# A change to a kernel

A Trainium2 kernel in raw Bass. Each change is traced through the code before it is run; then its result is given, and at the end why.

## The inputs

From the reference program:

~~~python
D_MODEL = 1024
BATCH = 1
SEQ = 512
DEPTH = 2
GRID_W = 64
CTX_LEN = 256
EPS = 1e-6
CONV_K = 3
DN_HEADS = 4
DN_DK = 128
DN_DV = 128
DN_DIRS = 2
DN_CHUNK = 64
ATT_HEADS = 8
ATT_KV_HEADS = 2
ATT_HD = 64
ATT_GROUPS = ATT_HEADS // ATT_KV_HEADS
Q_BLOCK = 128
ROPE_THETA = 10000.0
ROPE_AXIS_DIM = ATT_HD // 2
SC_DIM = D_MODEL
D_FF = 2816
N_EVEN = (DEPTH + 1) // 2
N_ODD = DEPTH // 2
DN_K_W = DN_HEADS * DN_DK
DN_V_W = DN_HEADS * DN_DV
DN_SCAL_W = DN_DIRS * DN_HEADS
ATT_Q_W = ATT_HEADS * ATT_HD
ATT_KV_W = ATT_KV_HEADS * ATT_HD
OFF_DN_K = 0
OFF_DN_V = OFF_DN_K + DN_K_W
OFF_DN_ALPHA = OFF_DN_V + DN_V_W
OFF_DN_BETA = OFF_DN_ALPHA + DN_SCAL_W
OFF_ATT_K = OFF_DN_BETA + DN_SCAL_W
OFF_ATT_V = OFF_ATT_K + ATT_KV_W
KV_COLS = OFF_ATT_V + ATT_KV_W
QO_DN_Q = 0
QO_DN_G = QO_DN_Q + DN_K_W
QO_ATT_Q = QO_DN_G + DN_V_W
Q_COLS = QO_ATT_Q + ATT_Q_W
PROJ_COLS = KV_COLS + Q_COLS
MIX_W = DN_V_W + ATT_Q_W
kernel_name = 'hybrid_deltanet_gqa_shortconv_dit_trunk'
~~~

The reference program's inputs, by name, type and shape:

~~~text
x: float32 [1, 512, 1024]
c: float32 [1, 1024]
ctx: float32 [1, 256, 1024]
c_ctx: float32 [1024]
mod_w: float32 [2, 1024, 6144]
mod_b: float32 [2, 6144]
norm_mix_pre: float32 [2, 1024]
norm_mix_post: float32 [2, 1024]
norm_ffn_pre: float32 [2, 1024]
norm_ffn_post: float32 [2, 1024]
hyb_w_in: float32 [1, 1024, 2832]
hyb_w_out: float32 [1, 1024, 1024]
dn_conv_w: float32 [1, 3, 1536]
dn_a_log: float32 [1, 2, 4]
dn_dt_bias: float32 [1, 2, 4]
dn_out_norm: float32 [1, 128]
att_q_norm: float32 [1, 64]
att_k_norm: float32 [1, 64]
sc_w_in: float32 [1, 1024, 3072]
sc_conv_w: float32 [1, 3, 1024]
sc_w_out: float32 [1, 1024, 1024]
ffn_w_up: float32 [2, 1024, 5632]
ffn_conv_w: float32 [2, 3, 2816]
ffn_w_down: float32 [2, 2816, 1024]
~~~

## The kernel

This version passes the check below. Parts that the changes do not touch are left out, as marked.

~~~python
import numpy as np
from contextlib import ExitStack
import concourse.bass as bass
from concourse import mybir
F32 = mybir.dt.float32
F32R = mybir.dt.float32r
ALU = mybir.AluOpType
ACT = mybir.ActivationFunctionType
AX = mybir.AxisListType
P = 128
D_MODEL, SEQ, CTX = 1024, 512, 256
ALL = CTX + SEQ
EPS = 1e-6
KC = D_MODEL // P
# ... lines 15 to 20 left out
NT = ALL // P
NTC = CTX // P
NL = NT - NTC
LEVELS = 7
CHUNK_ORDER = [[0, 1, 2, 3, 4, 5], [1, 0, 5, 4, 3, 2]]
MODS = 6 * KC
C_ID, C_ONE, C_TRI, C_STRICT, C_LVL, C_BLK = 0, 1, 2, 4, 6, 6 + 2 * LEVELS
# ... lines 28 to 33 left out
UW = 256
U_HYB, U_WOUT, U_UP0, U_DOWN0 = 0, 12, 16, 38
U_SCIN, U_SCOUT, U_UP1, U_DOWN1 = 50, 62, 66, 88
MSLOTS = 6
# ... lines 38 to 40 left out
def hybrid_trunk(nc, A, out):
    ctx = ExitStack()
    with ctx:
        base = [(nc.sbuf_base + 31) // 32 * 32]
        end = nc.sbuf_usable_end
        def place(name, cols, dt=F32, at=None):
            off = base[0] if at is None else at
            t = nc.alloc_sbuf_tensor_at(name, [P, cols], dt, offset=off)
            if at is None:
                base[0] += (cols * 4 + 31) // 32 * 32
            assert off + cols * 4 <= end, (name, off + cols * 4, end)
            return t
        def view(tile, pat, **k):
            return tile[:, :].rearrange(pat, **k)
        const = view(place("const", NCONST * P), "p (k n) -> p k n", n=P)
        x = view(place("x", KC * SEQ), "p (c t) -> p c t", t=SEQ)
        vec = view(place("vec", 5 * P), "p (k n) -> p k n", n=P)
        modv = view(place("modv", 2 * MODS * 2), "p (l m w) -> p l m w", l=2, w=2)
        cvec = view(place("cvec", KC * 2), "p (k w) -> p k w", w=2)
        pre_w = view(place("pre_w", 5 * KC), "p (k c) -> p k c", c=KC)
        post_w = view(place("post_w", 4 * KC), "p (k c) -> p k c", c=KC)
        eps = place("eps", 1)
        odev = place("head_dev", HEADS * NL)
        dev = place("norm_dev", 9 * NL)
        ring_at = base[0]
        raw = [place(f"w_raw{i}", KC * UW) for i in range(2)]
        whi = [place(f"w_hi{i}", KC * UW, F32R) for i in range(2)]
        wlo = [place(f"w_lo{i}", KC * UW, F32R) for i in range(2)]
        tmp_at = base[0]
        tmp = [place(f"tmp{i}", SEQ) for i in range(4)]
        R = base[0]
        K = 1024
        def region(name, cols, at, dt=F32):
            return place(name, cols, dt, R + int(at * K))
        h_hi = view(region("h_hi", KC * SEQ, 88, F32R), "p (c t) -> p c t", t=SEQ)
        h_lo = view(region("h_lo", KC * SEQ, 104, F32R), "p (c t) -> p c t", t=SEQ)
        qy, qz, qx = ([region(f"sum_{n}{i}", SEQ, 104 + 4 * k + 2 * i) for i in range(2)] for k, n in enumerate("yzx"))
        acc_y, acc_z = (region(f"sum_acc_{n}", SEQ, 116 + 2 * k) for k, n in enumerate("yz"))
# ... lines 79 to 85 left out
        cv = view(region("cv", KC * SEQ, 32), "p (c t) -> p c t", t=SEQ)
        xin = view(region("xin", NL * D_MODEL, 0), "p (n c) -> p n c", c=D_MODEL)
        cin = view(region("cin", NTC * D_MODEL, 16), "p (n c) -> p n c", c=D_MODEL)
        vrow = view(region("vrow", 5 * P, 24), "p (k n) -> p k n", n=P)
        ctmp = [region(f"ctmp{i}", CTX, 48 + i) for i in range(4)]
        mraw_a = [place(f"mod_raw_a{i}", 16 * P, F32, a0) for i, a0 in
                  enumerate([ring_at + KC * UW * 4 * j for j in range(2, 6)] + [R + j * K for j in (32, 40, 96, 104)])]
# ... lines 93 to 98 stand in the diff
        kT = view(region("kT", HEADS * ALL, 0), "p (h t) -> p h t", t=ALL)
        qT = view(region("qT", HEADS * SEQ, 12), "p (h t) -> p h t", t=SEQ)
        vT = view(region("vT", HEADS * ALL, 20), "p (h t) -> p h t", t=ALL)
        gT = view(region("gT", HEADS * SEQ, 32), "p (h t) -> p h t", t=SEQ)
        aq = view(region("aq", HEADS * SEQ, 40), "p (h t) -> p h t", t=SEQ)
        ak = region("ak", ALL, 48)
        av = region("av", ALL, 51)
# ... lines 106 to 112 left out
        smallv = view(region("dn_small", 8 * NT * 8, 69), "p (k n c) -> p k n c", k=8, c=8)
        abt = view(region("abt", NT * 16, 70.5), "p (n c) -> p n c", c=16)
# ... lines 115 to 117 left out
        for d in range(2):
            t, free = {}, list(spots[d])
            for n in ("tu", "zs", "bl", "ta", "tb", "qg", "kbvn", "bv", "kd", "nw"):
                a0 = free.pop(0)
# ... lines 122 to 125 left out
                v = region(f"dn_{n}{d}", w, a0)
                t[n] = view(v, "p (h t) -> p h t", t=P)
            DT.append(t)
        PTh = [view(region(f"PTh{i}", NT * SEQ, a0, F32R), "p (n t) -> p n t", t=SEQ) for i, a0 in enumerate((88, 57))]
        PTl = [view(region(f"PTl{i}", NT * SEQ, a0, F32R), "p (n t) -> p n t", t=SEQ) for i, a0 in enumerate((100, 69))]
        prob = [region(f"prob{i}", ALL, a0) for i, a0 in enumerate((81, 84, 54))]
        stat = region("att_stat", 4 * 32, 112)
        Vh = view(region("Vh", NT * P, 114, F32R), "p (n t) -> p n t", t=P)
        Vl = view(region("Vl", NT * P, 117, F32R), "p (n t) -> p n t", t=P)
# ... lines 135 to 138 left out
        def sem(name):
            if name not in sems:
                sems[name] = ctx.enter_context(nc.semaphore(name))
            return sems[name]
        def rep(eng, n, body, peel=0):
            for i in range(peel):
                body(i)
            if n - peel > 1:
                with eng.Fori(peel, n) as i:
                    body(i)
            elif n > peel:
                body(peel)
# ... lines 151 to 170 stand in the diff
        def rawcount(u, s):
            if isinstance(u, int):
                return sum(16 * (3 if 12 <= v < 16 else 4 if v in (10, 11) else 1) for v in range(s, u + 1, 2))
            return 8 * (u - s) + 16 + 112
        C = lambda k, n=1: const[:, k:k + n, :].rearrange("p k n -> p (k n)")
        ident, ones = C(C_ID), C(C_ONE)
        rv = [view(t, "p (k n) -> p k n", n=UW) for t in raw]
        wh = [view(t, "p (k n) -> p k n", n=UW) for t in whi]
        wl = [view(t, "p (k n) -> p k n", n=UW) for t in wlo]
# ... lines 180 to 196 left out
        def bc(a, n):
            return a.unsqueeze(2).to_broadcast([a.shape[0], a.shape[1], n])
        def bh(a, n):
            return a.unsqueeze(1).to_broadcast([a.shape[0], n, a.shape[1]])
        EVENTS = [(u, stream, r) for u in range(U_WOUT) for stream in (("ctx", "lat") if u < 6 else ("lat",))
                  for r in range(1 if u == 5 else 2)]
        EV = {(u, stream): n + 1 for n, (u, stream, r) in enumerate(EVENTS)}
        EV_LAT = [n + 1 for n, (u, stream, r) in enumerate(EVENTS) if stream == "lat"]
        LAT_BANK = {e[::2]: n % 4 for n, e in enumerate(e for e in EVENTS if e[1] == "lat")}
# ... lines 206 to 223 left out
        def item_col(e, j):
            return e * NT + j if e < 4 else 4 * NT + (e - 4) * NL + j if e < 8 else 4 * (NT + NL) + 2 * (NL * (e - 8) + j)
        item_cols = [slice(0, 4 * NT), slice(4 * NT, 4 * (NT + NL)), slice(4 * (NT + NL), 4 * (NT + NL) + 8 * NL + 2 * NT)]
# ... lines 227 to 235 left out
        def _(sp):
            w_in = A["hyb_w_in"][0].rearrange("(k p) n -> p k n", p=P)
            w_out = A["hyb_w_out"][0]
            sc_in = A["sc_w_in"][0].rearrange("(k p) n -> p k n", p=P)
            sc_out = A["sc_w_out"][0].rearrange("(k p) n -> p k n", p=P)
            up = [A["ffn_w_up"][f].rearrange("(k p) n -> p k n", p=P) for f in range(2)]
            down = [A["ffn_w_down"][f].rearrange("(k p) n -> p k n", p=P) for f in range(2)]
# ... lines 243 to 255 stand in the diff
                if k == 4:
                    sp.dma_start(cin[:, :, :], A["ctx"][0].rearrange("(n p) c -> p n c", p=P)).then_inc(sem("ctx_in"), 16)
                    sp.dma_start(xin[:, :, :], A["x"][0].rearrange("(n p) c -> p n c", p=P)).then_inc(sem("x_in"), 16)
                sp.dma_start(mraw_a[k][:, :], A["mod_w"][0][k * P:(k + 1) * P, 0:16 * P]).then_inc(sem(MOD_IN[k]), 16)
            for u in range(2):
                sp.dma_start(rv[u][:, :, :], w_in[:, :, u * UW:(u + 1) * UW]).then_inc(sem(f"w_raw{u}"), 16)
            sp.dma_start(const[:, 2:, :].rearrange("p k n -> p (k n)"), A["const"][:, 2 * P:]).then_inc(sem("const_rest"), 16)
            sp.dma_start(alog[:, 0:8], A["dn_a_log"][0].rearrange("d h -> (d h)").unsqueeze(0).to_broadcast([P, 8])).then_inc(sem("gate_in"), 16)
            sp.dma_start(alog[:, 8:16], A["dn_dt_bias"][0].rearrange("d h -> (d h)").unsqueeze(0).to_broadcast([P, 8])).then_inc(sem("gate_in"), 16)
            for u in range(2, 12):
                s = u % 2
                if u == 4:
                    sp.wait_ge(sem("h"), 2 * KC)
                raw_free(u)
                if u < 4:
                    sp.dma_start(rv[s][:, :, :], w_in[:, :, u * UW:(u + 1) * UW]).then_inc(sem(f"w_raw{s}"), 16)
                elif u == 4:
                    sp.dma_start(rv[s][:, :, :], w_in[:, :, O_AK:O_AK + UW]).then_inc(sem(f"w_raw{s}"), 16)
                elif u == 5:
                    sp.dma_start(rv[s][:, :, 0:P], w_in[:, :, O_ALPHA:O_ALPHA + P]).then_inc(sem(f"w_raw{s}"), 16)
                elif u < 8:
                    sp.dma_start(rv[s][:, :, :], w_in[:, :, O_Q + (u - 6) * UW:O_Q + (u - 5) * UW]).then_inc(sem(f"w_raw{s}"), 16)
                elif u < 10:
                    sp.dma_start(rv[s][:, :, :], w_in[:, :, O_G + (u - 8) * UW:O_G + (u - 7) * UW]).then_inc(sem(f"w_raw{s}"), 16)
                else:
                    for r in range(2):
# ... lines 282 to 287 stand in the diff
                cols = slice(q * UW, (q + 1) * UW)
                sp.dma_start(rv[s][:, 0:4, :], w_out[0:512, cols].rearrange("(k p) n -> p k n", p=P)).then_inc(sem(f"w_raw{s}"), 16)
                for a in range(2):
                    part = w_out[512 + 256 * a:768 + 256 * a, cols]
                    sp.dma_start(rv[s][HD * a:HD * (a + 1), 4:8, :], part.rearrange("(t p) n -> p t n", p=HD)).then_inc(sem(f"w_raw{s}"), 16)
# ... lines 293 to 299 stand in the diff
            load_wout(13)
            load_wout(14)
            load_wout(15)
            def ffn_loads(f, U_UP, U_DOWN):
                def upb(i):
                    for part in range(2):
                        u = 2 * i + (U_UP + part)
                        raw_free(u)
                        o = i * UW
                        sp.dma_start(rv[part][:, :, :], up[f][:, :, bass.ds(o + part * D_FF, UW)]).then_inc(sem(f"w_raw{part}"), 16)
                rep(sp, FC // 2, upb)
                def downb(i):
                    for q in range(6):
# ... lines 313 to 315 left out
                        o = i * (2 * UW) + (q // 3) * UW
                        sp.dma_start(rv[q % 2][:, 0:nk, :], down[f][:, k0:k0 + nk, bass.ds(o, UW)]).then_inc(sem(f"w_raw{q % 2}"), 16)
                rep(sp, 2, downb)
            ffn_loads(0, U_UP0, U_DOWN0)
            def cxb(i):
                for part in range(2):
                    raw_free(2 * i + (U_SCIN + part))
                    sp.dma_start(rv[part][:, :, :], sc_in[:, :, bass.ds(i * UW + (1 + part) * D_MODEL, UW)]).then_inc(sem(f"w_raw{part}"), 16)
            rep(sp, 4, cxb)
            def sqb(src, U0):
                def body(i):
                    for s in range(2):
                        raw_free(2 * i + (U0 + s))
                        sp.dma_start(rv[s][:, :, :], src[:, :, bass.ds(i * (2 * UW) + s * UW, UW)]).then_inc(sem(f"w_raw{s}"), 16)
                rep(sp, 2, body)
# ... lines 331 to 333 left out
            for n in range(NL):
                sp.wait_ge(sem("out_ev"), n + 1)
                sp.dma_start(out[0, n * P:(n + 1) * P, :], xT[:, n, :]).then_inc(sem("stored"), 16)
            sp.wait_ge(sem("stored"), 16 * NL)
        @block.tensor
        def _(pe):
# ... lines 340 to 347 left out
            def mm3_first(banks, s, xh, xl, h_count, names, shared=False):
                for k in range(KC):
                    pe.wait_ge(sem("h"), h_count + k + 1)
                    for r, b in enumerate(banks):
                        hi, lo = (w[s][:, k, r * P:(r + 1) * P] for w in (wh, wl))
                        own = r == 0 or not shared
                        mm(b, hi, xh[:, k, :], start=k == 0 and own, stop=False)
                        mm(b, hi, xl[:, k, :], start=False, stop=False)
                        i = mm(b, lo, xh[:, k, :], start=False, stop=k == KC - 1 and (r == 1 or not shared))
                        if k == KC - 1 and names[r]:
# ... lines 358 to 363 stand in the diff
                           start=first and j == 0, stop=last and j == n // P - 1)
                return i
            def rows(idx, n, b):
                pe.wait_ge(sem("rstd"), idx + 1)
                for j in range(n // P):
                    i = mm(bank(b, P, j * P), dev[:, NL * idx + j:NL * idx + j + 1].to_broadcast([P, P]), ident,
# ... lines 370 to 375 left out
            def mod_rows(k):
                if k != 3 and k != 5:
                    pe.wait_ge(sem(MOD_IN[k]), 16 * MOD_IN.count(MOD_IN[k]))
                for n in range(4):
                    i = mm(bank(n)[0:2], cvec[:, k, :], mraw_a[k][:, n * SEQ:(n + 1) * SEQ], start=k == 0, stop=k == KC - 1)
# ... lines 381 to 385 left out
            pe.wait_ge(sem("cvec"), 2)
# ... lines 387 to 412 left out
            for k, r in enumerate(V_ROWS):
# ... lines 414 to 441 left out
            for u in range(1, U_WOUT):
# ... lines 443 to 449 left out
                    for r in range(tiles):
                        i = mm3(bank(4 + u % 2, CTX, r * CTX), lambda w, k: cols(w, k, r), KC, hc_hi, hc_lo, s)
                    i.then_inc(sem("ctx_tile" if u < 5 else "tile"), 1)
                for r in range(tiles):
                    if lat >= 4:
                        pe.wait_ge(sem("ev"), cnt(EV_LAT[lat - 4]))
# ... lines 456 to 461 stand in the diff
                    pe.wait_ge(sem("ev"), EV[5, "lat"])
                    for n in range(NT):
                        i = tr(bank(4, 16, 16 * n), ab[0:16, n * P:(n + 1) * P], const[0:16, C_ID, 0:16])
                    i.then_inc(sem("abT"), 1)
                if u == 10:
                    pe.wait_ge(sem("const_rest"), 16)
                    pe.wait_ge(sem("g"), 1)
                    gm = smallv[:, 0].rearrange("p n c -> p (n c)")
                    for j, w in enumerate((C(C_TRI), C(C_TRI + 1), ones)):
                        i = mm(bank(5, 8 * NT, 64 * j), w, gm, start=True, stop=True)
# ... lines 472 to 489 left out
                               ident, start=True, stop=True)
                i.then_inc(sem("nrow"), 1)
            pe.wait_ge(sem("ev"), len(EVENTS))
            for e in ITEM_GROUPS[2]:
                if e < 12:
                    item_rows(e - 8)
# ... lines 496 to 506 stand in the diff
                    if s:
                        pe.wait_ge(sem("vn"), k - 1)
                    for h in range(HEADS):
                        i = mm(bank(3 * d, P, h * P), smallv[:, 0, n, 4 * d + h:4 * d + h + 1].to_broadcast([P, P]),
                               C(C_TRI + d), start=True, stop=True)
                    i.then_inc(sem("gc"), 1)
            pe.wait_ge(sem("dn_ready"), 1)
            gate_rows(0)
            for s in range(NT):
# ... lines 516 to 545 left out
                for l in range(LEVELS):
                    for d in range(2):
                        T, q = DT[d], (s * LEVELS + l) * 2 + d
                        if l == 0:
                            continue
                        pe.wait_ge(sem("Bl"), q + 1)
                        pe.wait_ge(sem("T"), q - 1)
# ... lines 553 to 559 stand in the diff
                            pe.wait_ge(sem("Bl"), q + 1)
                            pe.wait_ge(sem("TU0"), 2 * s + d + 1)
                            if CHUNK_ORDER[d][s] >= NTC:
                                pe.wait_ge(sem("egr"), 2 * s + d - 3)
                            pe.wait_ge(sem("bv"), 2 * s + d + 1)
                            for h in range(HEADS):
                                i = mm(bank(b0 + 1, P, h * P), T["bl"][:, h, :], T["tu"][:, h, :], start=True, stop=True)
# ... lines 567 to 576 left out
                        if l == LEVELS - 1:
# ... lines 578 to 583 left out
                for d in range(2):
                    T, k = DT[d], 2 * s + d
                    pe.wait_ge(sem("T"), (s + 1) * LEVELS * 2 - 1 + d)
# ... lines 587 to 597 left out
                if s < NT - 1:
                    gate_rows(s + 1)
                for d in range(2):
                    T, k, n = DT[d], 2 * s + d, CHUNK_ORDER[d][s]
                    pe.wait_ge(sem("vn"), k + 1)
                    if n >= NTC:
                        pe.wait_ge(sem("intra"), cnt(k - 3))
                        pe.wait_ge(sem("qg"), cnt(k - 3))
                        for h in range(HEADS):
                            mm(bank(3 * d + 1, P, h * P), S[d][:, h, :], T["qg"][:, h, :], start=True, stop=False)
                            i = mm(bank(3 * d + 1, P, h * P), T["kbvn"][:, h, :], T["tb"][:, h, :], start=False, stop=True)
                        i.then_inc(sem("o"), 1)
# ... lines 610 to 617 stand in the diff
            i.then_inc(sem("Vatr"), 1)
            for h in range(HEADS):
                pe.wait_ge(sem("osq"), h + 1)
                for j in range(NL):
                    i = mm(bank(6, 1, NL * (9 + h) + j), tmp[h][:, j * P:(j + 1) * P], ones[:, 0:1], start=True, stop=True)
            i.then_inc(sem("ost"), 1)
            pe.wait_ge(sem("orc"), 1)
# ... lines 625 to 630 left out
            def turn(i):
                pe.wait_ge(sem("Pn"), 2 * i + 2)
                pe.wait_ge(sem("PT"), i)
                for n in range(NT):
                    j = tr(bank(4 + n // 4, P, P * (n % 4)), prob[i % 3][:, n * P:(n + 1) * P], ident)
                j.then_inc(sem("Ptr"), 1)
            def values(hh, part):
                if part == 0:
# ... lines 639 to 642 left out
                for n in (2 * part, 2 * part + 1):
                    mm(b, Vh[:, n, :], PTh[hh % 2][:, n, :], start=n == 0, stop=False)
                    mm(b, Vh[:, n, :], PTl[hh % 2][:, n, :], start=False, stop=False)
                    j = mm(b, Vl[:, n, :], PTh[hh % 2][:, n, :], start=False, stop=n == NT - 1)
                if part == 2:
# ... lines 648 to 650 left out
            for i in range(A_HEADS * NQ + NQ + 1):
                if i < A_HEADS * NQ:
                    hh, qt = divmod(i, NQ)
# ... lines 654 to 663 left out
                mod_columns(mod_block(i, 3))
            tcol = lambda r: (lambda w, k: w[slot[0]][:, k, r * P:(r + 1) * P])
            slot = [0]
            def first_pair(b0, U, h_count, b_warm, lag=3):
                def k_tile(part, k):
                    for r in range(2):
                        b, hi, lo = bank(b0 + 2 * part + r), *(w[part][:, k, r * P:(r + 1) * P] for w in (wh, wl))
# ... lines 671 to 676 left out
                for k in range(KC):
                    pe.wait_ge(sem("h"), h_count + k + 1)
                    k_tile(0, k)
                    if k < lag:
                        warm(b_warm, 1)
                    if k == lag:
                        pe.wait_ge(sem("w_lo"), U + 2)
                    if k >= lag:
                        k_tile(1, k - lag)
                for k in range(KC - lag, KC):
                    k_tile(1, k)
            def sum_of(src, j, q, first=False, last=False):
                for n in range(NL):
                    i = mm(bank(sum_bank(j, q), 1, NL * q + n), src[:, n * P:(n + 1) * P], ones[:, 0:1],
# ... lines 691 to 708 left out
            def last_tile(j, dst, cols, nk, xh, xl, s, k0=0, first=True, hook=None):
                def part(a, b):
# ... lines 711 to 716 left out
                part(0, nk - 2)
# ... lines 718 to 722 left out
                return part(nk - 2, nk)
# ... lines 724 to 726 left out
            def out_units(u0, j, ready, count):
                b0 = out_base(j)
                for u in range(4):
                    s = u % 2
                    slot[0] = s
# ... lines 732 to 755 left out
            def turn_tile(src, n_done):
# ... lines 757 to 759 left out
                for n in range(NL):
                    i = tr(bank(spare(3), P, n * P), src[:, n * P:(n + 1) * P], ident)
# ... lines 762 to 767 left out
            def ffn(f, U_UP, U_DOWN):
                j = 2 * f + 1
                def up_pair(i, par, j0, first=False):
# ... lines 771 to 774 left out
                    for part in range(2):
                        slot[0] = part
                        pe.wait_ge(sem("w_lo"), 2 * i + (U_UP + 2 * j0 + part + 1))
                        for r in range(2):
                            pe.wait_ge(sem(("g" if part else "c3") + "_free"), cnt(2 * i + (FC * f + 2 * j0 + r - 3)))
                            mm3(bank(b0 + 2 * part + r), tcol(r), KC, h_hi, h_lo, part).then_inc(sem("tile"), 1)
# ... lines 781 to 787 left out
                for i in range(2):
                    for q in range(6):
                        slot[0] = q % 2
# ... lines 791 to 826 left out
            out_units(U_WOUT, 0, "mix0", lambda k: HEADS + k + 1 if k >= HEADS else HEADS)
# ... lines 828 to 830 left out
            def cx(i, par, j0):
# ... lines 832 to 835 left out
                for part in range(2):
                    slot[0] = part
                    pe.wait_ge(sem("w_lo"), 2 * i + (U_SCIN + 2 * j0 + part + 1))
                    for r in range(2):
                        pe.wait_ge(sem("scu" if part else "scc"), cnt(2 * i + (2 * j0 + r - 3)))
                        mm3(bank(b0 + 2 * part + r), tcol(r), KC, h_hi, h_lo, part).then_inc(sem("tile"), 1)
# ... lines 842 to 846 left out
            def gate_b(i):
                for s in range(2):
                    slot[0] = s
# ... lines 850 to 860 left out
        def _(act):
# ... lines 862 to 865 left out
            def first_squares(idx, src, n, waits):
                for c in range(KC):
# ... lines 868 to 870 left out
                    nc.scalar.activation((tmp if idx else ctmp)[c % 2][:, 0:n], src(c), ACT.Square).then_inc(sem("sq"), 1)
# ... lines 872 to 884 left out
            for w in range(2):
                nc.scalar.activation(cvec[:, :, w], bank(6, KC, P + KC * w), ACT.Silu).then_inc(sem("cvec"), 1)
            rows = lambda a: a.rearrange("l (c p) -> (l c) p", p=P)
            for k, r, a in ((0, V_MIXPRE, rows(A["norm_mix_pre"])), (0, V_MIXPOST, rows(A["norm_mix_post"])),
                            (0, V_FFNPRE, rows(A["norm_ffn_pre"])), (0, V_FFNPOST, rows(A["norm_ffn_post"])),
                            (0, V_DNOUT, A["dn_out_norm"]), (0, V_SCCONV, rows(A["sc_conv_w"][0])),
                            (1, 0, rows(A["mod_b"])), (2, 0, rows(A["dn_conv_w"][0])),
                            (3, 0, rows(A["ffn_conv_w"][0])), (4, 0, rows(A["ffn_conv_w"][1]))):
                act.dma_start(vrow[r:r + a.shape[0], k, :], a).then_inc(sem("vec_in"), 16)
            for half in range(2):
                act.dma_start(vrow[V_QN:V_QN + 1, 0, half * HD:(half + 1) * HD], A["att_q_norm"]).then_inc(sem("vec_in"), 16)
                act.dma_start(vrow[V_KN:V_KN + 1, 0, half * HD:(half + 1) * HD], A["att_k_norm"]).then_inc(sem("vec_in"), 16)
# ... lines 897 to 902 left out
            mod_copy(2)
            mod_copy(3)
            split_hi(1, 1)
            h_high(0, hc_hi, CTX, lambda c: modv[:, 0, c, 1:2])
            h_high(1, h_hi, SEQ, lambda c: modv[:, 0, c, 0:1])
            def products(slot):
# ... lines 909 to 914 stand in the diff
                    act.wait_ge(sem("nst"), e - 1)
                nc.scalar.activation(sqt[e % 2][:, 0:n], t, ACT.Square).then_inc(sem("nsq"), 1)
            def group_sd(g):
                act.wait_ge(sem("nst"), ITEM_GROUPS[g][-1] + 1)
                nc.scalar.activation(nsm[:, item_cols[g]], bank(ITEM_BANK[g])[:, item_cols[g]], ACT.Sqrt,
                                     scale=1.0 / HD if g == 2 else 1.0, bias=eps[:, :]).then_inc(sem("nsd"), 1)
            dnw = lambda k, j: vec[:, 2, 12 * k + j:12 * k + j + 1]
            for u in range(U_WOUT):
                act.wait_ge(sem("tile"), 2 * u + 2)
                if u + 2 < U_WOUT:
# ... lines 925 to 953 left out
                    group_sd(0)
                for e in ITEMS_IN.get(u, ()):
                    if e < 4:
                        act.wait_ge(sem("cvs"), 8)
                    elif e < 8:
                        act.wait_ge(sem("cvs"), N_CONV)
# ... lines 960 to 970 stand in the diff
            def start_chunk(s):
                for d in range(2):
                    k, T = 2 * s + d, DT[d]
                    act.wait_ge(sem("dA"), 2 * k + 2)
                    nc.scalar.activation(T["ta"][:, :, :], T["ta"][:, :, :], ACT.Exp).then_inc(sem("EA"), 1)
                for d in range(2):
# ... lines 977 to 981 left out
            for s in range(NT):
                for d in range(2):
                    k, n, T = 2 * s + d, CHUNK_ORDER[d][s], DT[d]
                    if n >= NTC:
                        act.wait_ge(sem("dB"), 2 * cnt(k - 3))
                        nc.scalar.activation(T["tb"][:, :, :], T["tb"][:, :, :], ACT.Exp).then_inc(sem("EB"), 1)
                        nc.scalar.activation(T["qg"][:, :, :].rearrange("p h t -> p (h t)"), bank(3 * d), ACT.Exp).then_inc(sem("egr"), 1)
                for l in range(LEVELS):
                    for d in range(2 if l else 0):
# ... lines 991 to 999 stand in the diff
                    nc.scalar.activation(T["nw"][:, :, :].rearrange("p h t -> p (h t)"), bank(3 * d + 2), ACT.Copy, scale=-1.0).then_inc(sem("nW"), 1)
                for d in range(2):
                    T, k = DT[d], 2 * s + d
                    act.wait_ge(sem("vnp"), k + 1)
                    nc.scalar.activation(T["kbvn"][:, :, :].rearrange("p h t -> p (h t)"), bank(3 * d), ACT.Copy).then_inc(sem("vn"), 1)
                if s < NT - 1:
# ... lines 1006 to 1018 left out
            def turn_hi(i):
                hh, qt = divmod(i, NQ)
# ... lines 1021 to 1029 left out
            for i in range(A_HEADS * NQ + NQ + 2):
# ... lines 1031 to 1039 left out
                for j in mod_block(i, 0):
                    act.wait_ge(sem(f"mod_in{j % MSLOTS}"), landed(j))
                    products(mraw_c[j % MSLOTS])
                if i == A_HEADS * NQ:
                    act.wait_ge(sem("mod_done"), 2 * PAIRS)
                    split_hi(U_WOUT, 0)
                    split_hi(U_WOUT + 1, 1)
# ... lines 1047 to 1117 left out
            y_units(U_WOUT, 0)
# ... lines 1119 to 1122 left out
            def cx(i, par, j0):
                tl = lambda r: 2 * i + (2 * j0 + r)
                for part in range(2):
                    act.wait_ge(sem("tile"), 4 * i + (2 * (U_SCIN + 2 * j0 + part) + 2))
                    split_hi(2 * i + (U_SCIN + 2 * j0 + part + 2), part)
                    for r in range(2):
                        if part == 0:
# ... lines 1130 to 1152 left out
        def _(dve):
# ... lines 1154 to 1182 left out
            for k, r in enumerate(V_ROWS):
# ... lines 1184 to 1195 left out
            V.tensor_tensor(modv[:, 0, 0:16, :], bank(0, 32).rearrange("p (m w) -> p m w", w=2),
                            bc(vec[:, 1, 0:16], 2), ALU.add).then_inc(sem("modv"), 1)
# ... lines 1198 to 1201 left out
            pre_weights(0, 0, KC, 0, V_MIXPRE)
            pre_weights(4, 0, KC, 1, V_MIXPRE).then_inc(sem("norm_w"), 1)
            dve.wait_ge(sem("norm_w"), 1)
            dve.wait_ge(sem("rrow"), 2)
            apply_pre(0, lambda c: xc[:, c, :], ctmp, bank(5, CTX), CTX, 4, lambda c: modv[:, 0, c, 1:2], hc_hi, hc_lo)
            split_lo(1, 1)
            apply_pre(1, lambda c: x[:, c, :], tmp, bank(7), SEQ, 0, lambda c: modv[:, 0, c, 0:1], h_hi, h_lo)
# ... lines 1209 to 1214 stand in the diff
                if u + 2 < U_WOUT:
                    split_lo(u + 2, u % 2)
                jobs = list(conv_jobs(u))
                for stream in ("ctx", "lat"):
                    mine = [j for j in jobs if j[0] == stream]
                    for _, r, dst, ps, j in mine:
                        dve.wait_ge(sem("cv1"), cnt(n1 + 2 - r if stream == "ctx" else n1 + 1))
# ... lines 1222 to 1231 left out
                if not jobs:
                    for e in EVENTS:
# ... lines 1234 to 1241 left out
                            dve.wait_ge(sem("tile"), 12 if u == 5 else 2 * u + r + 1)
                        if u == 4:
                            dst = (ak, av)[r][:, cols]
                        elif u == 5:
                            dst, ps = ab[0:16, cols], ps[0:16]
                        elif u < 10:
                            dst = gT[:, 2 * (u - 8) + r, :]
# ... lines 1249 to 1254 stand in the diff
                    dve.wait_ge(sem("abt"), 1)
                    dve.wait_ge(sem("gate_in"), 32)
                    V.tensor_tensor(smallv[:, 7], abt[:, :, 0:8], bh(alog[:, 8:16], NT), ALU.add).then_inc(sem("z"), 1)
                    dve.wait_ge(sem("z"), 1)
                    V.tensor_scalar(smallv[:, 5], smallv[:, 7], 0.0, None, ALU.max).then_inc(sem("gate_v"), 1)
                if u == 11:
                    recip(0)
                if u == 9:
# ... lines 1263 to 1267 left out
                    V.scalar_tensor_tensor(out=smallv[:, 0], in0=smallv[:, 5], scalar=-1.0, in1=bh(alog[:, 0:8], NT),
                                           op0=ALU.mult, op1=ALU.mult).then_inc(sem("g"), 1)
            dve.wait_ge(sem("gsum"), 1)
            sums = bank(5, 192).rearrange("p (j n c) -> p j n c", j=3, c=8)[:, :, 0:NT]
# ... lines 1272 to 1282 left out
                                       op0=ALU.mult, op1=ALU.mult).then_inc(sem("nrm"), 1)
            def att_normed(l):
                t, _, w = att_part(l)
                dve.wait_ge(sem("nrow"), 9 + l)
                V.scalar_tensor_tensor(out=t, in0=t, scalar=w, in1=bank(6, t.shape[1]), op0=ALU.mult,
                                       op1=ALU.mult).then_inc(sem("nrm"), 1)
            recip(1)
# ... lines 1290 to 1295 stand in the diff
            dve.wait_ge(sem("dn_ready"), 1)
            per = lambda k, n, d: bc(smallv[:, k, n, 4 * d:4 * d + 4], P)
            def rope(l):
                if l < 5:
                    t, b = rope_tile(l), tmp[l % 4][:, :]
                    dve.wait_ge(sem("nrm"), 9 + l)
# ... lines 1302 to 1318 left out
            for s in range(NT):
# ... lines 1320 to 1342 left out
                def block_mask(l):
                    for d in range(2):
# ... lines 1345 to 1349 left out
                        V.tensor_tensor(T["bl"][:, :, :], T["ta"][:, :, :], bh(C(C_LVL + LEVELS * d + l), HEADS),
                                        ALU.mult).then_inc(sem("Bl"), 1)
                for l in range(LEVELS):
                    if 1 <= l < LEVELS - 1:
                        block_mask(l + 1)
                    for d in range(2):
                        T, q = DT[d], (s * LEVELS + l) * 2 + d
                        for o, name in ((0, "T"), (HEADS, "U"))[:1 if l == LEVELS - 1 else 2]:
# ... lines 1358 to 1369 left out
                if s < NT - 1:
# ... lines 1371 to 1392 left out
            def norm_weights():
                dve.wait_ge(sem("mod_done"), 2 * PAIRS)
                V.tensor_tensor(modv[:, 0, 16:MODS, 0], bank(7, MODS - 16, 32), vec[:, 1, 16:MODS], ALU.add).then_inc(sem("modv"), 1)
                V.tensor_tensor(modv[:, 1, :, 0], bank(7, MODS, 16 + MODS), vec[:, 1, MODS:2 * MODS], ALU.add).then_inc(sem("modv"), 1)
# ... lines 1397 to 1424 left out
            def turn_lo(i):
                hh, qt = divmod(i, NQ)
# ... lines 1427 to 1435 left out
            for i in range(A_HEADS * NQ + NQ + 2):
# ... lines 1437 to 1447 left out
                if i == A_HEADS * NQ:
                    split_lo(U_WOUT, 0)
                    split_lo(U_WOUT + 1, 1)
# ... lines 1451 to 1522 left out
            def conv(src, acc, w, name, count, last):
                for r in range(2):
                    V.scalar_tensor_tensor(out=acc(r)[:, 1:SEQ], in0=src(r)[:, 0:SEQ - 1], scalar=w(0, r),
                                               in1=acc(r)[:, 1:SEQ], op0=ALU.mult, op1=ALU.add).then_inc(sem(name), 1)
                for r in range(2):
                    dve.wait_ge(sem(name), count(r))
                    V.scalar_tensor_tensor(out=acc(r)[:, 0:SEQ - 1], in0=src(r)[:, 1:SEQ], scalar=w(2, r),
                                               in1=acc(r)[:, 0:SEQ - 1], op0=ALU.mult, op1=ALU.add).then_inc(sem(last), 1)
# ... lines 1531 to 1565 left out
            y_units(U_WOUT, 0)
# ... lines 1567 to 1606 left out
        def _(pool):
# ... lines 1608 to 1612 left out
                    if c == 0:
                        i = G.tensor_copy(t4[2][:, 0:n], t4[0][:, 0:n])
                    else:
                        pool.wait_ge(sem("sqadd"), sq_adds(idx) + c)
                        i = G.tensor_tensor(t4[2][:, 0:n], t4[2][:, 0:n], t4[c % 2][:, 0:n], ALU.add)
                    i.then_inc(sem("sqadd"), 1)
            def mod_add(n, dst, a, b):
# ... lines 1620 to 1640 stand in the diff
                    k, n, T = 2 * s + d, CHUNK_ORDER[d][s], DT[d]
                    pool.wait_ge(sem("GA"), k + 1)
                    G.tensor_tensor(T["ta"][:, :, :], T["ta"][:, :, :], bc(smallv[:, 1, n, 4 * d:4 * d + 4], P), ALU.mult).then_inc(sem("Lb"), 1)
                    pool.wait_ge(sem("Lb"), k + 1)
                    if s:
                        pool.wait_ge(sem("Z"), z_count(s - 1, LEVELS - 1, d))
                    G.tensor_tensor(T["bl"][:, :, :], T["ta"][:, :, :], bh(C(C_LVL + LEVELS * d), HEADS), ALU.mult).then_inc(sem("Bl"), 1)
                for l in range(LEVELS):
# ... lines 1649 to 1654 left out
                                                ALU.mult).then_inc(sem("qg"), 1)
                    if l == 1:
                        for d in range(2):
                            k, n, T = 2 * s + d, CHUNK_ORDER[d][s], DT[d]
                            if n >= NTC:
                                pool.wait_ge(sem("QB"), cnt(k - 3))
                                G.tensor_tensor(T["tb"][:, :, :], T["tb"][:, :, :], bh(C(C_TRI + d), HEADS), ALU.mult).then_inc(sem("intra"), 1)
# ... lines 1662 to 1672 stand in the diff
                    if t > 1:
                        pool.wait_ge(sem("ya"), yz_adds(j, t - 1))
                    a, q = (acc_y, qy) if j < 3 else (tmp[2], tmp)
                    G.tensor_tensor(a[:, :], a[:, :], q[t % 2][:, :], ALU.add).then_inc(sem("ya"), 1)
                    if j < 3:
                        pool.wait_ge(sem("zsq"), KC * j + t + 1)
                        G.tensor_tensor(acc_z[:, :], acc_z[:, :], qz[t % 2][:, :], ALU.add).then_inc(sem("ya"), 1)
def constants():
# ... lines 1681 to 1687 left out
    for l in range(LEVELS):
        s = 1 << l
        low = (r // (2 * s) == q // (2 * s)) & (r // s % 2 == 1) & (q // s % 2 == 0)
        c[:, C_LVL + l], c[:, C_LVL + LEVELS + l] = low, low.T
# ... lines 1692 to 1699 left out
_INS = ['x', 'c', 'ctx', 'c_ctx', 'mod_w', 'mod_b', 'norm_mix_pre', 'norm_mix_post', 'norm_ffn_pre', 'norm_ffn_post',
# ... lines 1701 to 1714 left out
~~~

## The check

Each version is built for the chip and then run in the instruction-level simulator with its race detector on. The run must end, and the outputs must be finite and agree with the reference within bounds. A version can fail by a data race, a semaphore race, a deadlock, NaN or inf, wrong values, a read of memory that it has not written, or a refusal by the build. The simulator fills memory that was never written with NaN and refuses most reads of bytes that still belong to an earlier tile.

## Change 1, to the kernel above

~~~diff
--- before.py
+++ after.py
@@ -93,6 +93,9 @@
         mod_row = region("mod_row", 16 * P, 88)
         mraw_c = [view(place(f"mod_raw_c{i}", KC * UW, F32, ring_at + KC * UW * 4 * i), "p (k n) -> p k n", n=UW)
                   for i in range(MSLOTS)]
+        mraw_e = [view(place(f"mod_raw_e{i}", KC * UW, F32, a0), "p (k n) -> p k n", n=UW)
+                  for i, a0 in enumerate((tmp_at, R + 73 * K))]
+        macc = view(region("mod_sums", 4 * UW, 81), "p (j n) -> p j n", n=UW)
         hc_hi = view(region("hc_hi", KC * CTX, 57, F32R), "p (c t) -> p c t", t=CTX)
         hc_lo = view(region("hc_lo", KC * CTX, 65, F32R), "p (c t) -> p c t", t=CTX)
         xc = view(region("xc", KC * CTX, 73), "p (c t) -> p c t", t=CTX)
@@ -151,20 +154,19 @@
         def cnt(value):
             return max(value, 0) if isinstance(value, int) else value
         PAIRS = MODS - 8
-        DN_PAIRS = 24
+        EARLY = 24
         def acc_c(j):
             return 3 * (j + 1)
         def landed(j):
-            return 16 * (j // MSLOTS + 1)
+            return 16 * ((j - EARLY) // MSLOTS + 1)
+        def early_at(u):
+            return [j for j in range(EARLY) if j // 2 + 2 == u]
         def z_count(s, l, d):
             return (s * (LEVELS - 1) + l - 1) * 2 + d + 1
         def u_count(s, l, d):
             return (s * (LEVELS - 1) + l) * 2 + d + 1
-        MOD_LEVEL = [LEVELS * (j // 4) + 2 * (j % 4) for j in range(DN_PAIRS)]
         def mod_block(i, lag):
-            return [j for j in range(DN_PAIRS, PAIRS) if 7 * (j - DN_PAIRS) // 4 + lag == i]
-        def mod_at(q, lag):
-            return [j for j, q0 in enumerate(MOD_LEVEL) if q0 + lag == q]
+            return [j for j in range(EARLY, PAIRS) if 7 * (j - EARLY) // 4 + lag == i]
         MOD_IN = ["mod_a0", "mod_a1", "mod_a2", "mod_a2", "mod_a3", "mod_a3", "mod_a4", "mod_a4"]
         def sq_adds(idx):
             return KC * idx
@@ -243,13 +245,20 @@
             sp.dma_start(const[:, 0:2, :].rearrange("p k n -> p (k n)"), A["const"][:, 0:2 * P]).then_inc(sem("const_in"), 16)
             sp.dma_start(vrow[V_C:V_C + KC, 0, :], A["c"].rearrange("l (c p) -> (l c) p", p=P)).then_inc(sem("c_in"), 16)
             sp.dma_start(vrow[V_CCTX:V_CCTX + KC, 0, :], A["c_ctx"].rearrange("(c p) -> c p", p=P)).then_inc(sem("c_in"), 16)
+            def mod_source(j):
+                layer, part = divmod(8 + j, MODS // 2)
+                return A["mod_w"][layer].rearrange("(k p) n -> p k n", p=P)[:, :, part * UW:(part + 1) * UW]
+            def load_early(j):
+                if j == 0:
+                    sp.wait_ge(sem("h"), 2 * KC)
+                elif j >= 2:
+                    sp.wait_ge(sem("mod_acc"), acc_c(j - 2))
+                sp.dma_start(mraw_e[j % 2][:, :, :], mod_source(j)).then_inc(sem(f"mod_e{j % 2}"), 16)
             def load_mod_pair(j):
                 s = j % MSLOTS
-                layer, part = divmod(8 + j, MODS // 2)
-                src = A["mod_w"][layer].rearrange("(k p) n -> p k n", p=P)[:, :, part * UW:(part + 1) * UW]
-                if j >= MSLOTS:
+                if j >= EARLY + MSLOTS:
                     sp.wait_ge(sem("mod_done"), 2 * (j - MSLOTS + 1))
-                sp.dma_start(mraw_c[s][:, :, :], src).then_inc(sem(f"mod_in{s}"), 16)
+                sp.dma_start(mraw_c[s][:, :, :], mod_source(j)).then_inc(sem(f"mod_in{s}"), 16)
             def raw_free(u):
                 sp.wait_ge(sem("w_lo"), cnt(u - 1))
             for k in range(KC):
@@ -282,6 +291,8 @@
                         for a in range(2):
                             o, to = O_AQ + a * 4 * HD + (2 * (u - 10) + r) * HD, r * P + a * HD
                             sp.dma_start(rv[s][:, :, to:to + HD], w_in[:, :, o:o + HD]).then_inc(sem(f"w_raw{s}"), 16)
+                for j in early_at(u - 2):
+                    load_early(j)
             def load_wout(u):
                 s, q = u % 2, u - U_WOUT
                 raw_free(u)
@@ -293,7 +304,10 @@
             sp.wait_ge(sem("tile"), 2 * U_WOUT)
             sp.dma_start(cosT[:, :], A["cos"]).then_inc(sem("rope_in"), 16)
             sp.dma_start(sinT[:, :], A["sin"]).then_inc(sem("rope_in"), 16)
-            for j in range(PAIRS):
+            for u in range(U_WOUT - 2, U_WOUT + 2):
+                for j in early_at(u):
+                    load_early(j)
+            for j in range(EARLY, PAIRS):
                 load_mod_pair(j)
             sp.wait_ge(sem("mod_done"), 2 * PAIRS)
             load_wout(12)
@@ -358,6 +372,12 @@
                             i.then_inc(sem(names[r]), 1)
             def mod_column(m, acc):
                 mm(bank(7, 1, 16 + m), acc, ones[:, 0:1], start=True, stop=True).then_inc(sem("mod_done"), 1)
+            def mod_columns(pairs):
+                for j in pairs:
+                    pe.wait_ge(sem("mod_acc"), acc_c(j))
+                    acc = macc[:, j % 4, :] if j < EARLY else mraw_c[j % MSLOTS][:, 0, :]
+                    for part in range(2):
+                        mod_column(16 + 2 * j + part, acc[:, part * P:(part + 1) * P])
             def sum_columns(sq, idx, n, first, last):
                 for j in range(n // P):
                     i = mm(bank(6, 1, NL * idx + j), sq[:, j * P:(j + 1) * P], ones[:, 0:1],
@@ -456,6 +476,7 @@
                     i = mm3(bank(lat % 4), lambda w, k: cols(w, k, r), KC, h_hi, h_lo, s)
                     i.then_inc(sem("tile"), 1)
                     lat += 1
+                mod_columns(early_at(u - 2))
                 for e in ITEMS_IN.get(u - 1, ()):
                     item_stat(e)
                 if u == 7:
@@ -496,11 +517,8 @@
                 item_stat(e)
             for e in range(4, 8):
                 item_rows(e)
-            def mod_columns(pairs):
-                for j in pairs:
-                    pe.wait_ge(sem("mod_acc"), acc_c(j))
-                    for part in range(2):
-                        mod_column(16 + 2 * j + part, mraw_c[j % MSLOTS][:, 0, part * P:(part + 1) * P])
+            for u in range(U_WOUT - 2, U_WOUT + 2):
+                mod_columns(early_at(u))
             def gate_rows(s):
                 for d in range(2):
                     k, n = 2 * s + d, CHUNK_ORDER[d][s]
@@ -553,7 +571,6 @@
                         for h in range(HEADS):
                             i = mm(bank(3 * d, P, h * P), T["bl"][:, h, :], T["tu"][:, h, :], start=True, stop=True)
                         i.then_inc(sem("Z"), 1)
-                    mod_columns(mod_at(s * LEVELS + l, 4))
                     for d in range(2):
                         T, q, b0 = DT[d], (s * LEVELS + l) * 2 + d, 3 * d
                         if l == 0:
@@ -610,8 +627,6 @@
                     for h in range(HEADS):
                         i = mm(bank(3 * d + 2, P, h * P), T["kd"][:, h, :], T["kbvn"][:, h, :], start=True, stop=True)
                     i.then_inc(sem("Sp"), 1)
-            for q in range(LEVELS * NT, LEVELS * NT + 5):
-                mod_columns(mod_at(q, 4))
             pe.wait_ge(sem("S"), 2 * NT)
             for n in range(NT):
                 i = tr(bank(4 + n // 4, P, P * (n % 4)), av[:, n * P:(n + 1) * P], ident)
@@ -909,6 +924,11 @@
                 for k in range(KC):
                     i = nc.scalar.activation(slot[:, k, :], slot[:, k, :], ACT.Copy, scale=cvec[:, k, 0:1])
                 i.then_inc(sem("mod_prod"), 1)
+            def early_products(u):
+                for j in early_at(u):
+                    if j % 2 == 0:
+                        act.wait_ge(sem("mod_e0"), 16 * (j // 2 + 1))
+                        products(mraw_e[0])
             def square(e):
                 t, n = items[e]
                 if e >= 2:
@@ -960,11 +980,14 @@
                     else:
                         act.wait_ge(sem("ev"), EV[10, "lat"])
                     square(e)
+                early_products(u)
             group_sd(1)
             for e in range(10, 13):
                 act.wait_ge(sem("ev"), len(EVENTS))
                 square(e)
             group_sd(2)
+            for u in range(U_WOUT, U_WOUT + 2):
+                early_products(u)
             act.wait_ge(sem("gcv"), 3)
             for j in range(3):
                 nc.scalar.activation(smallv[:, 3 + j], smallv[:, 3 + j], ACT.Exp).then_inc(sem("ge"), 1)
@@ -991,9 +1014,6 @@
                         T = DT[d]
                         act.wait_ge(sem("Z"), z_count(s, l, d))
                         nc.scalar.activation(T["zs"][:, :, :].rearrange("p h t -> p (h t)"), bank(3 * d), ACT.Copy).then_inc(sem("Zs"), 1)
-                    for j in mod_at(s * LEVELS + l, 0):
-                        act.wait_ge(sem(f"mod_in{j % MSLOTS}"), landed(j))
-                        products(mraw_c[j % MSLOTS])
                 for d in range(2):
                     T, k = DT[d], 2 * s + d
                     act.wait_ge(sem("WT"), k + 1)
@@ -1209,6 +1229,11 @@
             def recip(g):
                 dve.wait_ge(sem("nsd"), g + 1)
                 V.reciprocal(nsm[:, item_cols[g]], nsm[:, item_cols[g]]).then_inc(sem("nrc"), 1)
+            def early_products(u):
+                for j in early_at(u):
+                    if j % 2:
+                        dve.wait_ge(sem("mod_e1"), 16 * (j // 2 + 1))
+                        V.tensor_tensor(mraw_e[1][:, :, :], mraw_e[1][:, :, :], bc(cvec[:, :, 0], UW), ALU.mult).then_inc(sem("mod_prod1"), 1)
             dnw = lambda k, j: vec[:, 2, 12 * k + j:12 * k + j + 1]
             n1 = n2 = 0
             for u in range(U_WOUT):
@@ -1249,6 +1274,7 @@
                         else:
                             dst = aq[:, 2 * (u - 10) + r, :]
                         V.tensor_copy(dst, ps).then_inc(sem("ev"), 1)
+                early_products(u)
                 if u == 8:
                     dve.wait_ge(sem("abT"), 1)
                     V.tensor_copy(abt[:, :, :].rearrange("p n c -> p (n c)"), bank(4, 16 * NT)).then_inc(sem("abt"), 1)
@@ -1290,6 +1316,9 @@
             for e in range(8):
                 normed(e)
             recip(2)
+            for u in range(U_WOUT, U_WOUT + 2):
+                early_products(u)
+            dve.wait_ge(sem("mod_done"), 2 * EARLY)
             dve.wait_ge(sem("ge"), 3)
             dve.wait_ge(sem("beta"), 1)
             V.tensor_tensor(smallv[:, 6], smallv[:, 1], smallv[:, 3], ALU.mult).then_inc(sem("dn_ready"), 1)
@@ -1620,21 +1649,21 @@
                 if n % 3:
                     pool.wait_ge(sem("mod_acc"), n)
                 G.tensor_tensor(dst, a, b, ALU.add).then_inc(sem("mod_acc"), 1)
-            def mod_half(n, slot):
-                w = 4 >> (n % 3)
-                mod_add(n, slot[:, 0:w, :], slot[:, 0:w, :], slot[:, w:2 * w, :])
+            def mod_parts(j):
+                early = j < EARLY
+                slot = mraw_e[j % 2] if early else mraw_c[j % MSLOTS]
+                pool.wait_ge(sem("mod_prod1" if early and j % 2 else "mod_prod"), j // 2 + 1 if early else j - EARLY // 2 + 1)
+                mod_add(3 * j, slot[:, 0:4, :], slot[:, 0:4, :], slot[:, 4:8, :])
+                mod_add(3 * j + 1, slot[:, 0:2, :], slot[:, 0:2, :], slot[:, 2:4, :])
+                if early and j >= 4:
+                    pool.wait_ge(sem("mod_done"), 2 * (j - 3))
+                mod_add(3 * j + 2, macc[:, j % 4, :] if early else slot[:, 0, :], slot[:, 0, :], slot[:, 1, :])
             post_squares(0)
             post_squares(1)
             pool.wait_ge(sem("h"), KC)
+            for j in range(EARLY):
+                mod_parts(j)
             pool.wait_ge(sem("rope_in"), 32)
-            def mod_parts(j, parts):
-                pool.wait_ge(sem("mod_prod"), j + 1)
-                for part in parts:
-                    mod_half(3 * j + part, mraw_c[j % MSLOTS])
-            def mod_level(q):
-                for lag, parts in ((3, (1, 2)), (2, (0,))):
-                    for j in mod_at(q, lag):
-                        mod_parts(j, parts)
             pool.wait_ge(sem("dn_ready"), 1)
             for s in range(NT):
                 for d in range(2):
@@ -1662,11 +1691,8 @@
                     if s == 0 and 1 <= l < 6:
                         pool.wait_ge(sem("shuf"), 2 * l - 1)
                         G.tensor_tensor(rope_tile(l - 1), rope_tile(l - 1), cosT[:, :], ALU.mult).then_inc(sem("rcos"), 1)
-                    mod_level(s * LEVELS + l)
-            for q in range(LEVELS * NT, LEVELS * NT + 4):
-                mod_level(q)
-            for j in range(DN_PAIRS, PAIRS):
-                mod_parts(j, (0, 1, 2))
+            for j in range(EARLY, PAIRS):
+                mod_parts(j)
             for j in range(4):
                 for t in range(1, ACC):
                     pool.wait_ge(sem("ysq"), KC * j + t + 1)
~~~

### Trace

1. The diff, in order.
   - Views: `mraw_e[0]` (8 KiB at `tmp_at`), `mraw_e[1]` (R+73K to R+81K), `macc` (4 KiB at R+81K).
   - Helpers: `EARLY = 24`; `landed` is rebased; `early_at(u)`; `MOD_LEVEL` and `mod_at` go.
   - SP: `load_early` uses semaphores `mod_e0` and `mod_e1`. It is called at unit u for `early_at(u-2)`, then for 10 to 13 after the rope loads. `load_mod_pair` now starts at 24.
   - PE: `mod_columns` moves forward and writes bank 7 inside the unit loop and before `gate_rows`. The delta-net calls go.
   - ACT: even early pairs, on `mod_prod`. DVE: odd early pairs, on `mod_prod1`, plus a wait on `mod_done` 48.
   - Pool: `mod_parts(j)` does all three adds. The early ones come before `rope_in`; the level calls go.

2. Is every pair covered once? `j // 2 + 2 == u` gives u=2: 0,1; u=9: 14,15; u=10: 16,17; u=13: 22,23. SP covers u-2 from 0 to 9, then 10 to 13. PE covers u-2 up to 9, then 10 to 13. ACT and DVE cover u to 11 in the loop, then 12 and 13. Pool runs 0 to 23, then 24 to 39. Each pair meets SP, PE and Pool once and one of ACT and DVE once, in increasing order.

3. Semaphore values. ACT increments `mod_prod` 12 times for the even early pairs. Pool waits `j // 2 + 1`: j=0 gives 1, j=22 gives 12. Late j=24 gives 24-12+1=13 and j=39 gives 28, which equals 12+16. `mod_prod1` for j=1 is 1 and for j=23 is 12. `landed(24)` is 16 on `mod_in0` (24%6=0); `landed(30)` is 32. `mod_done` reaches 48 after j=23 and 80 after j=39, matching `2 * PAIRS`.

4. Could two DMAs in flight share `mod_e0`? `load_early(2)` waits `mod_acc` >= `acc_c(0)` = 3. That follows Pool's adds on pair 0, which follow ACT's wait for the full 16. The previous DMA has landed, so the Trainium skill's warning about shared DMA semaphores is not triggered. For `mod_in0`, j=30 waits `mod_done` 50, after column pair 24. No ambiguity.

5. Slot reuse. The third add reads `slot[:, 0, :]` and writes `macc`, so `mod_acc` = 3(j+1) means that the slot is free. SP waits exactly that before j+2. Pool's dependent adds wait `mod_acc` n for n=1,2 mod 3. The first add of j touches only a slot already ordered by the product semaphore. `macc[j%4]` at j=4 waits `mod_done` 2, both columns of pair 0; at j=23 it waits 40, both of pair 19. Late results stay in `mraw_c[..][:, 0, :]`, and slot reload at j waits `2*(j-5)`, columns of j-6.

6. First writes over old bytes. `mraw_e[0]` is 8×256×4=8192 bytes, exactly the four `tmp` tiles. `mraw_e[1]` is exactly `xc`. `load_early(0)` waits `h` >= 16, the count PE uses for both streams; both `apply_pre` calls precede it, and j=1 follows on the same queue after that wait. The printed users of `ctmp`, `tmp` and `xc` feed those results. `macc` begins where `xc` ends, and the printed tiles in 81 to 85 are `prob[0]` and `prob[1]`, used in attention. The locations of `sqt`, `cosT` and `nsm` are left out, so an overlap there cannot be tested.

7. Later use of the same bytes. `rope` writes `tmp[l % 4]` and the `DT` tiles may use 73K upward. DVE waits `mod_done` 48 before incrementing `dn_ready`; PE, Pool and `rope` wait `dn_ready`, and ACT's `start_chunk` waits `dA`. After 48 columns all products, adds and PE reads of `macc` are done. The removal of the delta-net calls therefore leaves no early reader behind.

8. Operands. DVE multiplies [P,8,256] by `bc(cvec[:, :, 0], UW)`: [P,8] becomes [P,8,256]. Both inputs are full-partition SBUF, so they start in one quadrant. `cvec` is written by ACT; PE waits `cvec` 2 and DVE consumed the modulation sums built from it long before. Pool touches only SBUF. PE's `macc` slice is [P,128] fp32 against `ones[:, 0:1]`, as with the old accumulator.

9. Is there a cycle in the unit loop? SP at u=4 loads raw 4, then pairs 0,1. DVE in iteration 2 splits unit 4, already issued, then waits pair 1. SP at u=5 needs `w_lo` >= 4, reached in DVE iteration 1, loads raw 5, then waits `mod_acc` 3 and 6, supplied after iteration 2 of ACT and DVE. PE at unit 4 writes its tiles, then waits `mod_acc` for 0,1, again iteration 2. Pool j=4 needs column pair 0 from PE unit 4. Each wait points backward.

10. Middle and end. PE at u=10 waits pairs 12,13, then `g`. DVE raises `g` in iteration 9 after pair 15. Pair 15 is loaded at SP u=11 after `mod_acc` 42 (pair 13). Pool pair 13 needs `mod_done` 20, column pair 9, issued at PE u=8. No dependence on `g`.
    Iteration 10 of ACT and DVE waits pairs 16,17, which SP loads only after `tile` 24. Can PE reach 24 first? Its unit-11 tiles have `lat` 21 and 22 and wait events of `lat` 17 and 18, which are unit 9. They need unit 11's split, done in iteration 9. So 24 is reached before iteration 10's early wait matters. Pair 16 then waits `mod_acc` 45; Pool 14 needs `mod_done` 22, column pair 10, from PE u=9. This closes.

11. The tail. ACT's squares 10 to 12 wait all events, which need DVE iteration 11, which needs pair 19 and so `mod_acc` 54 (pair 17). Pool 17 needs `mod_done` 28, column pair 13, from PE u=10. Pair 19's own column is issued later, but neither its load nor its product waits for it. Pool 18 and 19 need `mod_done` 30 and 32, columns 14 and 15, issued at PE u=11 before any wait for all events.
    Pairs 20 to 23: Pool 20 needs `mod_done` 34, column 16, issued by PE after `item_rows(4..7)`. Their products on DVE follow `recip(2)`, which needs only group statistics already issued. Loading 22 needs `mod_acc` 63, so Pool 20. PE waits pairs in order, and `gate_rows` comes later. No cycle.

12. PSUM. Mod columns now enter bank 7, columns 32 upward, from unit 4. DVE's `apply_pre(1)` read of bank 7 ended before `h` 16. Latent tiles use banks 0 to 3, context 4 and 5, `abT` 4, gate sums 5, attention rows 6. Mod columns are single `start=True, stop=True` matmuls, so a cleared bank loses none of their values. Is `ITEM_BANK` or a row bank 7? An ACT read of `bank(ITEM_BANK[g])` beside a PE write there would collide, by the Trainium skill's PSUM page. Those lines are left out and no printed line places an item in bank 7.

13. Weighing. Counts, slot reuse, numeric content and the deadlock walk all close. The riskiest new access is the reuse of `tmp` and `xc` as landing slots, closed by `sp.wait_ge(sem("h"), 2 * KC)` before and `dve.wait_ge(sem("mod_done"), 2 * EARLY)` after. What stays open is an unseen placement of `sqt` or an unseen bank 7 use, which would be a data race. The printed lines point to a pass.

Verdict before the run: it passes the check (chance of passing: 75 in 100).

### Result

The version passed the check.

## Why change 1 passed

A near version deadlocked:

~~~text
DeadlockException: Deadlock detected!
simulate(): machine quiescent with 29 timeline(s) still parked — deadlock:
  core 0 I-1116: parked on SemWait { wait: SyncWait { sync_type: semaphore, id: 113, ant_name: Some("w_lo"), wait_mode: sem_ge_imm, wait_value: Some(5), wait_reg: None }, receive_overhead_ns: 12 }
  core 0 I-12276: parked on SemWait { wait: SyncWait { sync_type: semaphore, id: 217, ant_name: Some("mod_prod"), wait_mode: sem_ge_imm, wait_value: Some(1), wait_reg: None }, receive_overhead_ns: 35 }
[cut]
~~~

From that version to this one:

~~~diff
--- before.py
+++ after.py
@@ -292,5 +292,5 @@
                             o, to = O_AQ + a * 4 * HD + (2 * (u - 10) + r) * HD, r * P + a * HD
                             sp.dma_start(rv[s][:, :, to:to + HD], w_in[:, :, o:o + HD]).then_inc(sem(f"w_raw{s}"), 16)
-                for j in early_at(u):
+                for j in early_at(u - 2):
                     load_early(j)
             def load_wout(u):
@@ -305,5 +305,5 @@
             sp.dma_start(cosT[:, :], A["cos"]).then_inc(sem("rope_in"), 16)
             sp.dma_start(sinT[:, :], A["sin"]).then_inc(sem("rope_in"), 16)
-            for u in range(U_WOUT, U_WOUT + 2):
+            for u in range(U_WOUT - 2, U_WOUT + 2):
                 for j in early_at(u):
                     load_early(j)
~~~

The tightest place is the SP queue, which carries both the weight units and the early modulation pairs. `load_early(2)` waits `mod_acc` 3, so it needs ACT's product of pair 0. ACT makes that at the end of iteration 2, and DVE makes pair 1 at the end of its own iteration 2. Both come after that iteration's split of unit 4.

In this version `for j in early_at(u - 2)` puts pairs 0 and 1 behind raw unit 4 and pairs 2 and 3 behind raw unit 5. The wait therefore stands after the load that it depends on.

The near version had `early_at(u)`. SP reached `load_early(2)` right after raw unit 3 and waited there for `mod_acc` 3. Unit 4 was never issued, its split never ran, and pair 0 was never multiplied.

The message fits. `w_lo` 5 is unit 4's split, since units 0 to 3 give 4. `mod_prod` 1 is Pool's wait for pair 0. I-1116 is likely PE's unit 4 wait, and I-12276 likely Pool's. The SP wait is not among the lines shown.

The second hunk, starting at `U_WOUT - 2`, loads pairs 16 to 19, which the shift leaves out of the unit loop. The deciding rule comes from the code: each queue meets its waits in program order.

The trace in hindsight. The forecast was right. Step 9 decided it: unit 4 is issued before pairs 0 and 1, and the `mod_acc` 3 wait comes after unit 5's load.

Step 11 is false in "DVE iteration 11, which needs pair 19 and so `mod_acc` 54". The `ev` copies of iteration 11 precede `early_products(u)`, so the last event needs only pair 17, whose load waits `mod_acc` 48 (pair 15). The true dependence is weaker, so the finding stands.

Steps 6 and 12 rested on left-out lines: the places of `sqt`, `cosT` and `nsm`, and `ITEM_BANK`. The pass settles these doubts for the simulator run only; nothing was run on a chip.

To carry over. When extra loads that wait on consumers are added to a queue that also feeds those consumers, check for each such wait that every load the consumer needs before its release is already issued ahead of it on that queue.
